# A change to a kernel

A Trainium2 kernel in raw Bass. Each change is traced through the code before it is run; then its result is given, and at the end why.

## The inputs

From the reference program:

~~~python
D_MODEL = 1024
BATCH = 1
SEQ = 256
DEPTH = 2
D_MIX = D_MODEL
S5_WIDTH = D_MIX // 2
S5_GROUP_CH = 16
S5_GROUPS = S5_WIDTH // S5_GROUP_CH
S5_STATE = 64
S5_CHUNK = 128
GLA_WIDTH = D_MIX - S5_WIDTH
GLA_HEADS = 4
GLA_DK = GLA_WIDTH // 2
GLA_HEAD_K = GLA_DK // GLA_HEADS
GLA_HEAD_V = GLA_WIDTH // GLA_HEADS
GLA_GATE_RANK = 16
GLA_GATE_TAU = 16.0
GLA_CHUNK = 64
IN_SPLITS = (S5_WIDTH, S5_WIDTH + GLA_DK, S5_WIDTH + 2 * GLA_DK, S5_WIDTH + 2 * GLA_DK + GLA_WIDTH, S5_WIDTH + 2 * GLA_DK + 2 * GLA_WIDTH)
IN_COLS = S5_WIDTH + 2 * GLA_DK + 2 * GLA_WIDTH + GLA_GATE_RANK
D_FF = 7 * D_MODEL // 2
N_EXPERTS = 8
TOP_K = 2
N_DENSE = (DEPTH + 1) // 2
N_MOE = DEPTH // 2
DN_ALPHA = (2.0 * DEPTH) ** 0.25
DN_BETA = (8.0 * DEPTH) ** -0.25
N_MOD = 6
MOD_STD = 0.1
LN_EPS = 1e-5
RMS_EPS = 1e-6
CHUNK = 64
Q_BLOCK = 128
N_MEM = 256
EPS = 1e-6
DA_HEADS = 4
DA_DIM = 64
DA_VDIM = 2 * DA_DIM
SB_HEADS = 4
SB_DIM = 64
MLA_HEADS = 4
MLA_NOPE = 64
MLA_ROPE = 32
MLA_V = 64
def setup_inputs(seed=0):
    out = dict(first_inputs(seed))
    for name, value in second_inputs(seed + 1).items():
        if name != "x":
            out[name + "_2"] = value
    return out
def setup_inputs(seed=0):
    import zlib
    import numpy as np
    out = dict(_drawn_inputs(seed))
    spreads = {}
    factors = {'mod_b': 2.893,
     's5_lam_re': 64.0,
     's5_lam_im': 40.216,
     's5_log_dt': 4.942,
     's5_b_re': 25.698,
     's5_b_im': 45.076,
     's5_c_re': 8.0,
     's5_c_im': 20.488,
     's5_b_glu': 8.0,
     'gla_b_alpha': 8.0,
     'gla_head_gain': 4.893,
     'moe_b_router': 3.514,
     'mix_norm_g_2': 3.693,
     'da_q_norm_g_2': 8.0,
     'da_k_norm_g_2': 8.0,
     'da_lambda_2': 2.681,
     'da_subln_g_2': 8.0,
     'sb_out_g_2': 8.0,
     'mla_cq_norm_g_2': 8.0,
     'mla_ckv_norm_g_2': 6.389,
     'mla_q_norm_g_2': 8.0,
     'mla_k_norm_g_2': 8.0,
     'mla_out_g_2': 8.0,
     'memx_norm_g_2': 8.0,
     'mem_norm_g_2': 8.0,
     'mem_q_norm_g_2': 8.0,
     'mem_k_norm_g_2': 8.0,
     'ffn_norm_g_2': 3.627}
    for name, (base, spread) in spreads.items():
        noise = np.random.default_rng([zlib.crc32(name.encode()), seed]).standard_normal(out[name].shape)
        drawn = base * np.exp(spread * noise) if base else spread * noise
        out[name] = jnp.asarray(drawn.astype(out[name].dtype))
    for name, factor in factors.items():
        out[name] = (out[name] * factor).astype(out[name].dtype)
    return out
~~~

## The kernel

This version passes the check below. Parts that the changes do not touch are left out, as marked.

~~~python
import math
import numpy as np
import concourse.bass as bass
from concourse import mybir
from contextlib import ExitStack
F32 = mybir.dt.float32
F32R = mybir.dt.float32r
ALU = mybir.AluOpType
ACT = mybir.ActivationFunctionType
AX = mybir.AxisListType
ADD, SUB, MUL, MAX, MIN = ALU.add, ALU.subtract, ALU.mult, ALU.max, ALU.min
D, F, L = 1024, 3584, 2
# ... lines 13 to 17 left out
NCV, CV = 4, 1024
# ... lines 19 to 83 left out
    def then_inc(self, signal, step=None):
        assert self.told is None, (signal.name, step)
        dry = self.eng.e is None
        self.told = (signal, signal.count(step, dry))
        if not dry:
            self.raw.then_inc(signal.sem, signal.by)
        return self
# ... lines 91 to 99 left out
    def wait_ge(self, signal, count, step=None):
        if self.e is not None:
            self.wait(signal, signal.value(count, step))
# ... lines 103 to 159 left out
class Tensor(Engine):
    ordered = False
    def mm(self, o, l, r, start, stop):
        return self.did(lambda: self.e.matmul(o, l, r, start=start, stop=stop))
    def mm3(self, o, ah, al, bh, bl, start, stop):
        self.mm(o, ah, bh, start, False)
        self.mm(o, ah, bl, False, False)
        return self.mm(o, al, bh, False, stop)
# ... lines 168 to 182 left out
        self.parts, self.raw, self.before = [], None, None
class Part:
    def __init__(self, i, load, src, hi, lo, kk, k0, last):
        self.i, self.load, self.src, self.hi, self.lo, self.kk, self.k0, self.last = i, load, src, hi, lo, kk, k0, last
        self.prev, self.both, self.los, self.his, self.pair = None, None, 0, 0, None
class Weights:
# ... lines 189 to 192 left out
        self.hi = signal(name + "weights_hi")
        self.lo = signal(name + "weights_lo")
        self.used = signal(name + "weights_used")
        self.raw_used = signal(name + "raw_weights_used")
        self.raw_added = signal(name + "raw_weights_added")
        self.loads, self.parts, self.of, self.raws = [], [], {}, {}
    def plan(self, key, src, kt, n, raw=None, ring=NCV, both=False):
# ... lines 200 to 202 left out
        for g in range(0, kt, kg):
# ... lines 204 to 216 left out
            kk = min(kn, CV // n)
            for k in range(0, kn, kk):
# ... lines 219 to 225 left out
                hi, lo = self.pairs[at // 2]
# ... lines 227 to 244 left out
    def fetch(self, sp, loads):
        for ld in loads:
            if ld.before is not None:
                if ld.before.raw is not None:
                    sp.wait_ge(*ld.before.raw)
                else:
                    sp.wait_ge(self.lo, ld.before.parts[-1].los)
# ... lines 252 to 254 left out
    def his(self, a, n):
        for p in self.parts[self.next_hi:self.next_hi + n]:
            if p.i and p.his == self.parts[p.i - 1].his:
                continue
            for q in (p, p.pair):
                if q is not None and q.prev is not None:
                    a.wait_ge(self.used, q.prev + 1)
            a.wait_ge(self.landed[p.load.slot], p.load.use)
            if p.both is not None:
                a.act(p.both[1], p.both[0], ACT.Copy).then_inc(self.hi)
            else:
                a.act(p.hi, p.src, ACT.Copy).then_inc(self.hi)
        self.next_hi += n
    def los(self, v, n):
        for p in self.parts[self.next_lo:self.next_lo + n]:
            if p.both is not None:
                v.wait_ge(self.hi, p.his)
                v.tt(p.both[2], p.both[0], p.both[1].bitcast(F32), SUB).then_inc(self.lo)
            elif p.i == 0 or p.los != self.parts[p.i - 1].los:
                v.wait_ge(self.hi, p.his)
                v.tt(p.lo, p.src, p.hi.bitcast(F32), SUB).then_inc(self.lo)
# ... lines 276 to 320 left out
def build(nc, w):
    ctx = ExitStack()
    with ctx:
# ... lines 324 to 336 left out
        HTR = sbr("HTR", 4096).rearrange("p (z n) -> p z n", z=2)
        with nc.sbuf_tensor("WF", [128, 2 * NCV * CV], F32) as WF:
            pass
        WH, WL = sbr("WH", NCV * CV), sbr("WL", NCV * CV)
# ... lines 341 to 350 left out
        with nc.sbuf_tensor("AR", [128, AR_N], F32) as AR:
# ... lines 352 to 358 left out
        PS = ctx.enter_context(nc.psum_tensor("PS", [128, 8, 512], F32))
        scratch = nc.dram_tensor("bias_scratch", (8, 384), F32, kind="Internal").ap()
        HT8 = tuple(HTR[:, z, :].rearrange("p (k n) -> p k n", k=8) for z in range(2))
# ... lines 362 to 372 left out
        def tok(t):
            return slice(t * 128, (t + 1) * 128)
# ... lines 375 to 391 left out
        W = Weights(signal, "", RG, PAIRS)
# ... lines 393 to 402 left out
        def plan_moe(P):
            todo = [(e, n) for e in range(NE) for n in range(7)]
            for j in range(len(todo) + 1):
                if j < len(todo):
                    e, n = todo[j]
                    cs = slice(n * 512, (n + 1) * 512)
# ... lines 409 to 529 left out
        def a_sums_in(a):
            a.wait_ge(sums_v, 0, "clear")
            for group, dsts in zip(SUMS, SUMS_AT):
                for (c, n), at in zip(group, dsts):
                    a.dma(at[0:1, :], w["mod_b"][1:2, c:c + n]).then_inc(sums_in)
        def v_sums(v, i):
            g = i // 4
            v.wait_ge(sums_in, 3)
            for k in (i % 4 * 2, i % 4 * 2 + 1):
                ld = W.of["sums", i, k][0]
                v.wait_ge(W.landed[ld.slot], ld.use)
                for m, at in enumerate(SUMS_AT[g]):
                    x = v.stt(at, ld.dst[:, m, :], sm(24 + k, 1), at, MUL, ADD)
                x.then_inc(W.raw_added)
        def pe_sums(pe, ready):
            pe.wait_ge(*W.of["sums", 3, 7][0].raw)
            ready()
# ... lines 547 to 554 left out
        def pe_row_sums(pe):
            for i, (src, dst, h) in enumerate(ROW_SUMS):
# ... lines 557 to 561 left out
        def v_row_sums(v):
            for i, (src, dst, h) in enumerate(ROW_SUMS):
# ... lines 564 to 574 left out
        def pe_h_mod(pe, r, ready=lambda t: None):
# ... lines 576 to 581 left out
            ready(0)
            for q in range(4):
                turn(q, 0)
            for q in range(4):
                yield
                if q == 0:
                    ready(1)
                turn(q, 1).then_inc(hm_pe, f"q{q}")
        def v_h_mod(v, r, l, isc, then=lambda: None):
# ... lines 591 to 597 left out
            def low(q):
                v.wait_ge(hm_a, r, f"h{q}")
                v.tt(HT8[1][:, 2 * q:2 * q + 2, :], H[:, q % 2, 0:512].rearrange("p (k n) -> p k n", k=2),
                     HT8[0][:, 2 * q:2 * q + 2, :].bitcast(F32), SUB).then_inc(hm_v, f"l{q}")
# ... lines 602 to 605 left out
        def a_h_mod(a, r):
            for q in range(4):
                yield
                a.wait_ge(hm_v, r, f"t{q}")
                a.act(HT8[0][:, 2 * q:2 * q + 2, :], H[:, q % 2, 0:512].rearrange("p (k n) -> p k n", k=2),
                      ACT.Copy).then_inc(hm_a, f"h{q}")
        def pe_project(pe, key, blocks, first, ready, free=lambda j: None):
            ready(2)
            for j, (c0, nb) in enumerate(blocks):
                i = first + j
                banks = (4, 5) if j % 2 == 0 else (6, 7)
                for p in W.of[(*key, j)]:
# ... lines 618 to 622 left out
                    pe.wait_ge(W.lo, p.los)
                    for t in range(2):
                        for k in range(p.kk):
                            kk = p.k0 + k
                            ready(kk)
                            x = pe.mm3(PS[:, banks[t], 0:nb], HT8[0][:, kk, tok(t)], HT8[1][:, kk, tok(t)], p.h3[:, k, :],
                                       p.l3[:, k, :], kk == 0, kk == 7)
                    x.then_inc(W.used)
        def a_project(a, key, blocks, PR, ahead, scale=1.0, ready=lambda: None):
            for j, (c0, nb) in enumerate(blocks):
                parts = W.of[(*key, j)]
                for _ in range(ahead[j]):
                    yield
                    W.his(a, 1)
                yield
                a.wait_ge(W.used, parts[-1].i + 1)
                ready()
                a.act(PR[:, 0, c0:c0 + nb], PS[:, 4 if j % 2 == 0 else 6, 0:nb], ACT.Copy, scale=scale).then_inc(proj_a)
        def v_project(v, key, blocks, PR, ahead, between=lambda j: None, scale=1.0):
            for j, (c0, nb) in enumerate(blocks):
                parts = W.of[(*key, j)]
                for _ in range(ahead[j]):
                    yield
                    W.los(v, 1)
                yield
                v.wait_ge(W.used, parts[-1].i + 1)
# ... lines 649 to 674 left out
        KE = WF[:, 1536:3072].rearrange("p (l n) -> p l n", l=NLEV)
# ... lines 676 to 689 left out
        def pe_gla(pe, l):
            for t in range(2):
                x = pe.tr(PS[0:16, 0, tok(t)], PR1[:, t, 2048:2064], IDN)
# ... lines 693 to 708 left out
            for t in range(2):
                for c in range(2):
                    x = pe.tr(PS[:, 1, t * 256 + c * 128:t * 256 + c * 128 + 128], tA[:, c, tok(t)], IDN)
# ... lines 712 to 714 left out
            for i, (ch, c) in enumerate((ch, c) for ch in range(3) for c in range(2)):
# ... lines 716 to 721 left out
            for c in range(2):
                def scores(i):
# ... lines 724 to 727 left out
                    for lev in range(7):
                        o = PS[:, 1, lev * 128:(lev + 1) * 128] if lev < 4 else PS[:, 2, (lev - 4) * 128:(lev - 3) * 128]
                        kk = KE[p0:p0 + 64, lev, tok(t)] if lev < 6 else kT[p0:p0 + 64, c, tok(t)]
                        qq = QE[p0:p0 + 64, lev, tok(t)] if lev < 6 else qT[p0:p0 + 64, c, tok(t)]
                        x = pe.mm(o, kk, qq, True, True)
                    x.then_inc(gla_pe, f"sc{c}{i}")
                def out(i):
# ... lines 735 to 739 left out
                    for o in range(2):
                        ch = 2 * t + o
                        if ch:
                            if i:
                                pe.wait_ge(gla_pe, l, f"o{c}{i - 1}")
                            x = pe.mm(oo, QB[p0:p0 + 64, o, c, tok(t)], STT[p0:p0 + 64, ch - 1, c, :], False, o == 1)
# ... lines 746 to 768 left out
        def v_gla(v, l):
# ... lines 770 to 806 left out
            for i, (ch, c) in enumerate((ch, c) for ch in range(3) for c in range(2)):
# ... lines 808 to 1025 left out
        def pe_s5_rows(pe):
            yield
            pe.wait_ge(sw_v, 0, "rows")
            for i, row in enumerate((27, 26, 16, 17, 19, 14, 20, 21, 22, 23, 24, 25)):
# ... lines 1030 to 1142 left out
        def pe_s5(pe, l):
# ... lines 1144 to 1153 left out
            for q in range(4):
                for z in range(2):
                    for s in range(4):
                        for j in range(4):
                            r = slice(32 * j, 32 * j + 32)
# ... lines 1159 to 1165 left out
            for q in range(4):
                for j in range(4):
                    i = 4 * q + j
                    hs = slice((4 * j + q) * 64, (4 * j + q) * 64 + 63)
# ... lines 1170 to 1298 left out
        yT, yE, gE = hview(0, 4), tuple(HT8[z][:, 0:4, :] for z in range(2)), tuple(HT8[z][:, 4:8, :] for z in range(2))
        glu_pe, glu_v, glu_a = signal("glu_pe"), signal("glu_v"), signal("glu_a")
        def pe_transposes(pe, src, nb, banks, told, width=128, perm=IDN, rev=False, ready=None):
            for k0 in range(0, nb, 2):
                if ready is not None:
                    ready(k0)
# ... lines 1305 to 1311 left out
        def pair(b, k=2, width=128):
# ... lines 1313 to 1317 left out
        def pe_glu(pe, l):
# ... lines 1319 to 1325 left out
            for p in W.of["glu", l]:
                yield
                pe.wait_ge(W.lo, p.los)
                pe.wait_ge(glu_v, l, "y")
                for o in range(4):
                    for k in range(p.kk):
                        kk = p.k0 + k
                        x = pe.mm3(PS[:, 4 + o, 0:256], p.h3[:, k, o * 128:(o + 1) * 128],
                                   p.l3[:, k, o * 128:(o + 1) * 128], yT[0][:, kk, :], yT[1][:, kk, :], kk == 0, kk == 3)
                x.then_inc(W.used)
# ... lines 1336 to 1339 left out
            for h in range(2):
                for p in W.of["w_out", l, h]:
                    yield
                    pe.wait_ge(W.lo, p.los)
                    if p.k0 < 4:
                        pe.wait_ge(glu_v, l, f"e{p.k0}")
                    for t in range(2):
                        for k in range(p.kk):
                            kk = p.k0 + k
                            x = pe.mm3(PS[:, 2 * t + h, :], HT8[0][:, kk, tok(t)], HT8[1][:, kk, tok(t)], p.h3[:, k, :],
                                       p.l3[:, k, :], kk == 4, kk == 3)
                    x.then_inc(W.used)
        def v_glu(v, l):
# ... lines 1353 to 1355 left out
            for i, k0 in enumerate((0, 2)):
                yield
                v.wait_ge(glu_a, l, f"g{k0}")
                v.tt(gE[1][:, k0:k0 + 2, :], pair(i), gE[0][:, k0:k0 + 2, :].bitcast(F32), SUB).then_inc(glu_v, f"g{k0}")
# ... lines 1360 to 1370 left out
        def a_glu(a, l):
            yield
            a.act(yT[0], Y2, ACT.Copy, scale=0.5).then_inc(glu_a, "y")
            for i, k0 in enumerate((0, 2)):
                yield
                a.wait_ge(glu_pe, l, f"g{k0}")
                a.act(gE[0][:, k0:k0 + 2, :], pair(i), ACT.Copy).then_inc(glu_a, f"g{k0}")
            yield
            a.wait_ge(W.used, W.of["glu", l][-1].i + 1)
# ... lines 1380 to 1389 left out
        def pe_matmul_out(pe, key, src, kt):
            for h in range(2):
                for p in W.of[(*key, h)]:
                    pe.wait_ge(W.lo, p.los)
                    for t in range(2):
                        for k in range(p.kk):
                            kk = p.k0 + k
                            x = pe.mm3(PS[:, 2 * t + h, :], src[0][:, kk, tok(t)], src[1][:, kk, tok(t)], p.h3[:, k, :],
                                       p.l3[:, k, :], kk == 0, kk == kt - 1)
                    x.then_inc(W.used)
# ... lines 1400 to 1404 left out
        def v_ln_sum(v, gt, t, h):
            c = slice(h * 512, (h + 1) * 512)
# ... lines 1407 to 1416 left out
        def v_post_ln(v, r, gt, parts):
            for t in range(2):
                yield
                v.wait_ge(W.used, parts[0].i + 1)
                v_ln_sum(v, gt, t, 0)
            for t in range(2):
                yield
                v.wait_ge(W.used, parts[1].i + 1)
# ... lines 1425 to 1431 left out
            for t in range(2):
                v.tt(to[:, t], X[:, t], GAIN, MUL)
                yield
                x = v.tt(to[:, t], to[:, t], BIAS_LN, ADD)
                if t:
                    x.then_inc(ln_v, "rest")
                yield
        def a_post_ln(a, r):
            yield
            a.act(sm(92, 1), COL[:, 1:2], ACT.Sqrt)
            for t in range(2):
                yield
                a.wait_ge(ln_v, r, f"var{t}")
                a_root(a, t, 1).then_inc(ln_a, f"root{t}")
        def a_ln_rows(a, l, name, after):
            if after is not None:
                a.wait_ge(ln_v, after, "rest")
            for at, x in ((GAIN, "g"), (BIAS_LN, "b")):
                a.dma(at, rowb(w[f"ln_{name}_{x}"][l, :])).then_inc(ln_in)
        def pe_out(pe, l):
            def x():
                yield from pe_glu(pe, l)
                yield from pe_h_mod(pe, 2 * l + 1, lambda t: pe.wait_ge(ln_v, 2 * l, f"n{t}"))
            def jobs():
                yield from pe_s5_jobs(pe, 1, (2, 3), JOBS[:8])
                yield
                pe.wait_ge(glu_a, 0, "t2")
                yield from pe_s5_jobs(pe, 1, (4, 5, 6, 7), JOBS[8:])
            weave(pe, f"out{l}", x=x(), r=once(lambda: pe_second_in(pe)) if l else jobs())
        def v_out(v, l):
            def x():
                yield from v_glu(v, l)
                yield from v_post_ln(v, 2 * l, GTM, [W.of["w_out", l, h][-1] for h in range(2)])
                yield from v_h_mod(v, 2 * l + 1, l, 4)
            def los():
                for _ in range(14):
                    yield
                    W.los(v, 1)
            def jobs():
                yield
                v.wait_ge(glu_v, 0, "e2")
                v_s5_cx(v, 1)
                yield from v_s5_jobs(v, 1, (4, 5, 6, 7), JOBS[8:])
            weave(v, f"out{l}", x=x(), w=los(), r=v_second_in(v) if l else jobs())
        def a_out(a, l):
            def x():
                yield from a_glu(a, l)
                yield from a_post_ln(a, 2 * l)
                yield from a_h_mod(a, 2 * l + 1)
            def his():
                for _ in range(14):
                    yield
                    W.his(a, 1)
            weave(a, f"out{l}", x=x(), w=his(), r=a_second_out(a) if l else a_s5_jobs(a, 1, (2, 3), JOBS[:8]))
        SG = AR[:, 2048:3072].rearrange("p (t n) -> p t n", t=2)
        AC = AR[:, 3072:4096].rearrange("p (t n) -> p t n", t=2)
# ... lines 1488 to 1515 stand in the diff
            for t, hs in ((0, (0, 1)), (1, (0,)), (1, (1,))):
                for p in parts:
                    pe.wait_ge(W.lo, p.los)
                    i = p.k0
                    for h in hs:
                        c = slice(h * 512, (h + 1) * 512)
                        x = pe.mm3(PS[:, t * 2 + h, :], AT[0][:, i, tok(t)], AT[1][:, i, tok(t)], p.h3[:, 0, c], p.l3[:, 0, c],
                                   False, i == 3)
                    if (t, h) == (1, 1):
                        x.then_inc(W.used)
                if (t, h) != (1, 1):
                    x.then_inc(ffn_pe, f"down{t}{h}")
        def v_ffn_ln(v, last):
            v.wait_ge(ffn_pe, 0, "down01")
            for h in range(2):
                v_ln_sum(v, GTF, 0, h)
            v_ln_var(v, 0)
            v.wait_ge(ffn_pe, 0, "down10")
            v_ln_sum(v, GTF, 1, 0)
            v_ln_scale(v, 1, 0, X)
            v.wait_ge(W.used, last.i + 1)
            v_ln_sum(v, GTF, 1, 1)
            v_ln_var(v, 1)
            v_ln_scale(v, 1, 1, X)
        def a_ffn_ln(a):
            roots = a_post_ln(a, 1)
            run(roots, 3)
            W.his(a, 4)
            run(roots)
        def pe_ffn(pe, gate, up, down, nblk, r0, ready, sums=None):
            for n in range(nblk):
                r = r0 + n
                if n:
                    for t in range(2):
                        pe.wait_ge(ffn_a, r - 1, f"sg{t}")
                beside = n == sums
                pe_up(pe, W.of[gate(n)], 4, ready,
                      (lambda: pe_sums(pe, lambda: pe.wait_ge(ffn_v, r - 1, "lo0"))) if beside else None)
                if beside:
                    pe.wait_ge(sums_a, 1)
                if n:
                    for t in range(2):
                        pe.wait_ge(ffn_v, r - 1, f"lo{t}")
                if up is not None:
                    pe_up(pe, W.of[up(n)], 5, ready)
                if n:
                    pe_down(pe, W.of[down(n - 1)], r - 1, n == 1, False)
                if n == 0 and up is None:
                    pe.idle(PS[:, 0, 0:128], KC, 10)
                for t in range(2):
                    pe.wait_ge(ffn_v, r, f"ac{t}")
                    for i in range(4):
                        x = pe.tr(PS[:, 5 + 2 * t, i * 128:(i + 1) * 128], AC[:, t, i * 128:(i + 1) * 128], IDN)
                    x.then_inc(ffn_pe, f"at{t}")
            if up is None:
                pe_down(pe, W.of[down(nblk - 1)], r0 + nblk - 1, False, True)
            else:
                pe_down_ln(pe, W.of[down(nblk - 1)], r0 + nblk - 1)
        def v_ffn(v, up, down, nblk, r0, between=nothing, beside=nothing):
            for n in range(nblk):
                between()
                r = r0 + n
                W.los(v, 4)
                beside(n)
                if up is not None:
                    W.los(v, 4)
                for t in range(2):
# ... lines 1583 to 1585 left out
                    if up is None:
                        v.tt(AC[:, t], SG[:, t], SG[:, t], MUL).then_inc(ffn_v, f"ac{t}")
                    else:
                        v.wait_ge(W.used, W.of[up(n)][-1].i + 1)
                        v.tt(AC[:, t], SG[:, t], PS[:, 5 + 2 * t, :], MUL).then_inc(ffn_v, f"ac{t}")
                if n:
                    W.los(v, 4)
                for t in range(2):
                    v.wait_ge(ffn_a, r, f"hi{t}")
                    v.tt(AT[1][:, :, tok(t)], PS[:, 5 + 2 * t, :].rearrange("p (k n) -> p k n", k=4),
                         AT[0][:, :, tok(t)].bitcast(F32), SUB).then_inc(ffn_v, f"lo{t}")
            if up is None:
                W.los(v, 4)
        def a_ffn(a, gate, up, down, nblk, r0, scale=lambda t: 1.0, ready=lambda: None, beside=nothing):
            for n in range(nblk):
                r = r0 + n
                W.his(a, 4)
                beside(n)
                a.wait_ge(W.used, W.of[gate(n)][-1].i + 1)
                ready()
                for t in range(2):
                    if n:
                        a.wait_ge(ffn_v, r - 1, f"ac{t}")
                    a.act(SG[:, t], PS[:, 4 + 2 * t, :], ACT.Relu if up is None else ACT.Silu,
                          scale=scale(t)).then_inc(ffn_a, f"sg{t}")
                if up is not None:
                    W.his(a, 4)
                if n:
                    W.his(a, 4)
                    a.wait_ge(W.used, W.of[down(n - 1)][-1].i + 1)
                for t in range(2):
                    a.wait_ge(ffn_pe, r, f"at{t}")
                    a.act(AT[0][:, :, tok(t)], PS[:, 5 + 2 * t, :].rearrange("p (k n) -> p k n", k=4),
                          ACT.Copy).then_inc(ffn_a, f"hi{t}")
            if up is None:
                W.his(a, 4)
# ... lines 1622 to 1630 left out
        def a_second_in(a):
            a.dma(SMALL[0:32, 16:24], w["rel_bias_2"][:, :]).then_inc(gc_in)
            for i, n in enumerate(("mix_norm_g", "memx_norm_g", "ffn_norm_g", "mem_norm_g")):
                a.dma(CB[16 * i:16 * i + 16, 256:384], w[n + "_2"].rearrange("l (j p) -> (l j) p", p=128)).then_inc(gc_in)
            for i, n in enumerate(("da_q_norm_g", "da_k_norm_g")):
# ... lines 1636 to 1664 left out
        def pe_router(pe):
            pe.wait_ge(rt_v, 0, "rw")
            for t in range(2):
                for k in range(8):
                    x = pe.mm3(PS[:, t, 0:8], HT8[0][:, k, tok(t)], HT8[1][:, k, tok(t)], RWR[0][:, k, :], RWR[1][:, k, :],
# ... lines 1670 to 1677 left out
        def v_router(v):
            one8 = COL[:, 1:2].broadcast_to([128, 8])
            lg, mx, gt_, eq, cs, ex = (AR[:, 8528 + i * 8:8536 + i * 8] for i in range(6))
            for t in range(2):
# ... lines 1682 to 1686 left out
                v.scan(cs, one8, eq)
                v.red(sm(280, 1), gt_, ADD)
                v.ts(cs, cs, sm(280, 1), 2.0, ADD, ALU.is_le)
                v.tt(eq, eq, cs, MUL)
# ... lines 1691 to 1726 left out
        def pe_moe(pe, P, s_pe, s_v, s_a):
# ... lines 1728 to 1741 left out
            def put_back(e):
                u = e % 2
                pe.wait_ge(s_a, e, "gm0")
                for t in range(2):
                    x = pe.tr(PS[:, 2, tok(t)], PP[:, u, t], IDN)
                x.then_inc(s_pe, "pb")
            def up(parts, b, u):
                for pair in zip(parts[::2], parts[1::2]):
                    pe.wait_ge(P.hi, pair[0].his)
                    for p in pair:
                        for k in range(p.kk):
                            kk = p.k0 + k
                            for z in range(2):
                                pe.mm(PS[:, b, :], HE[z][:, u, kk, :], p.h3[:, k, :], kk == 0 and z == 0, False)
                    pe.wait_ge(P.lo, pair[0].los)
                    for p in pair:
                        for k in range(p.kk):
                            kk = p.k0 + k
                            x = pe.mm(PS[:, b, :], HE[0][:, u, kk, :], p.l3[:, k, :], False, kk == 7)
                        x.then_inc(P.used)
            def scatter(e, t):
                u = e % 2
                pe.wait_ge(s_a, e, "pt")
                for h in range(2):
                    c = slice(h * 512, (h + 1) * 512)
# ... lines 1767 to 1771 left out
                    pe.mm(PS[:, 2 + h, :], PT[:, u, tok(t)], DE[0][:, c], True, False)
                    pe.mm(PS[:, 2 + h, :], PT[:, u, tok(t)], DE[1][:, c], False, True).then_inc(s_pe, f"sc{t}{h}")
            def scatter_last():
                e, u = NE - 1, (NE - 1) % 2
                pe.wait_ge(s_a, e, "pt")
                for h in range(2):
                    yield
                    c = slice(h * 512, (h + 1) * 512)
                    pe.wait_ge(s_v, e, f"de{h}")
                    pe.wait_ge(s_v, e - 1, f"acc1{h}")
                    for t in range(2):
                        pe.mm(PS[:, 2 + 2 * t + h, :], PT[:, u, tok(t)], DE[0][:, c], True, False)
                        pe.mm(PS[:, 2 + 2 * t + h, :], PT[:, u, tok(t)], DE[1][:, c], False, True).then_inc(s_pe, f"sc{t}{h}")
            def down_last(j):
                for h in range(2):
                    c = slice(h * 512, (h + 1) * 512)
                    for p in P.of[("moe_down", *todo[j])]:
                        pe.wait_ge(P.lo, p.los)
                        pe.wait_ge(s_v, j, "at")
                        i = p.k0
                        x = pe.mm3(PS[:, h, :], EAT[0][:, j % 2, i, :], EAT[1][:, j % 2, i, :], p.h3[:, 0, c], p.l3[:, 0, c],
                                   False, i == 3)
                        if h:
                            x.then_inc(P.used)
                    if h == 0:
                        x.then_inc(s_pe, "dn0")
            def down(j):
                e, n = todo[j]
                parts = P.of["moe_down", e, n]
                cs = [slice(h * 512, (h + 1) * 512) for h in range(2)]
                for pair in zip(parts[::2], parts[1::2]):
                    pe.wait_ge(P.hi, pair[0].his)
# ... lines 1804 to 1807 left out
                    for p in pair:
                        i = p.k0
                        for z in range(2):
                            for h in range(2):
                                pe.mm(PS[:, h, :], EAT[z][:, j % 2, i, :], p.h3[:, 0, cs[h]], n == 0 and i == 0 and z == 0, False)
                    pe.wait_ge(P.lo, pair[0].los)
                    for p in pair:
                        i = p.k0
                        for h in range(2):
                            x = pe.mm(PS[:, h, :], EAT[0][:, j % 2, i, :], p.l3[:, 0, cs[h]], False, n == 6 and i == 3)
                        x.then_inc(P.used)
# ... lines 1819 to 1821 left out
            for j, (e, n) in enumerate(todo):
# ... lines 1823 to 1849 left out
        def v_moe(v, P, s_pe, s_v, s_a, part, beside=nothing):
# ... lines 1851 to 1864 left out
            def scatter(e, t):
                for h in range(2):
                    c = slice(h * 512, (h + 1) * 512)
# ... lines 1868 to 1870 left out
            def gate(e, h):
                c = slice(h * 512, (h + 1) * 512)
                if e == LAST and h == 0:
                    v.wait_ge(s_pe, 0, "dn0")
                else:
                    v.wait_ge(P.used, P.of["moe_down", e, 6][-1].i + 1)
                v.tt(GATED[:, c], PS[:, h, :], GTF[:, c], MUL).then_inc(s_v, f"gate{h}")
            def result(e, h, src):
                c = slice(h * 512, (h + 1) * 512)
# ... lines 1880 to 1891 left out
            def add_last(t, h):
                c = slice(h * 512, (h + 1) * 512)
                v.wait_ge(s_pe, LAST, f"sc{t}{h}")
                v.stt(ACC[:, t, c], PS[:, 2 + 2 * t + h, :], CW[:, LAST, t:t + 1], ACC[:, t, c], MUL, ADD)
            def last():
# ... lines 1897 to 1913 left out
            for j, (e, n) in enumerate(todo):
                u = j % 2
                P.los(v, 2)
                if j:
                    low(j - 1)
                P.los(v, 6 if j else 2)
                v.wait_ge(s_a, j, "sg")
                v.wait_ge(P.used, P.of["moe_up", e, n][-1].i + 1)
# ... lines 1922 to 1926 left out
                P.los(v, 4)
# ... lines 1928 to 1937 left out
            return last
        def v_moe_over(v):
            v.cp(KEPT[:, 0:1024], PS[:, 0:2, :].rearrange("p b n -> p (b n)"))
            v.cp(KEPT[:, 1024:1536], PTR.bitcast(F32))
            OW.los(v, 4)
# ... lines 1943 to 1947 left out
        def a_moe(a, P, s_pe, s_v, s_a, part, beside=nothing):
# ... lines 1949 to 1958 left out
            def gathered(e, g):
                if e >= 2:
                    a.wait_ge(P.used, P.of["moe_up", e - 2, 6][-1].i + 1)
                a.act(HE[0][:, e % 2, g * 4:g * 4 + 4, :], GM[:, g], ACT.Copy).then_inc(s_a, f"he{g}")
            def evacuate(j):
                if j >= 2:
                    a.wait_ge(P.used, P.of[("moe_down", *todo[j - 2])][-1].i + 1)
# ... lines 1966 to 1972 left out
            def results(e):
                if e:
                    a.wait_ge(s_pe, e - 1, "sc11")
                for h in range(2):
                    yield
                    c = slice(h * 512, (h + 1) * 512)
# ... lines 1979 to 1981 left out
                    else:
                        a.wait_ge(P.used, P.of["moe_down", e, 6][-1].i + 1)
# ... lines 1984 to 1989 left out
            for j, (e, n) in enumerate(todo):
                u = j % 2
                more = e + 1 < NE
                P.his(a, 2)
                if j:
                    evacuate(j - 1)
                P.his(a, 4 if j else 2)
                a.wait_ge(P.used, P.of["moe_gate", e, n][-1].i + 1)
# ... lines 1998 to 2000 left out
                if j:
                    P.his(a, 2)
                P.his(a, 2)
                if n in (3, 4) and more:
                    modulate(e + 1, n - 3, (0, 1))
                P.his(a, 2)
# ... lines 2007 to 2018 left out
        def overflow(eng, key, program):
# ... lines 2020 to 2036 left out
            if eng.e is None:
# ... lines 2038 to 2063 left out
        def a_rms(a, ready, r, key, told, n, at):
            a.wait_ge(ready, r, key)
            a_root(a, at, 2 * n).then_inc(told, key)
        def v_rms_end(v, ready, r, key, x, n, d, gain, st, at):
            v.wait_ge(ready, r, key)
# ... lines 2069 to 2073 left out
        def pe_norm(pe, r, ready, banks=(4, 5, 6, 7)):
            for i, k0 in enumerate(range(0, 8, 2)):
                yield
                ready(i)
# ... lines 2078 to 2082 left out
        def v_norm(v, r, gain, banks=(4, 5, 6, 7)):
            for i, k0 in enumerate(range(0, 8, 2)):
                yield
                v.wait_ge(nt_a, r - 1, f"nh{i}")
                for k in range(2):
                    x = v.stt(HT8[1][:, k0 + k, :], PS[:, banks[i], k * 256:(k + 1) * 256], gain[:, k0 + k:k0 + k + 1],
                              HT8[0][:, k0 + k, :].bitcast(F32), MUL, SUB)
# ... lines 2090 to 2098 left out
        def a_norm(a, r, gain, banks=(4, 5, 6, 7)):
            for i, k0 in enumerate(range(0, 8, 2)):
                yield
                a.wait_ge(nt_pe, r - 1, f"np{i}")
                for k in range(2):
                    x = a.act(HT8[0][:, k0 + k, :], PS[:, banks[i], k * 256:(k + 1) * 256], ACT.Copy, scale=gain[:, k0 + k:k0 + k + 1])
# ... lines 2105 to 2124 left out
        def pe_second(pe, l, moe_rest):
            if l == 0:
                yield from moe_rest
                yield from pe_h_mod(pe, 4, lambda t: pe.wait_ge(ln_v, 3, f"n{t}"))
                ready = lambda k: pe.wait_ge(hm_v, 4, f"l{k // 2}")
            else:
# ... lines 2131 to 2134 left out
                ready = lambda k: pe.wait_ge(nt_v, 3 * l - 1, f"nl{k // 2}")
            yield from pe_project(pe, ("w_in2", l), BLOCKS2, FIRST[2 + l], ready,
                                  lambda j: pe.wait_ge(mm_a, l, "v") if j == 1 else None)
        def v_second(v, l, moe_rest):
            if l == 0:
# ... lines 2140 to 2148 left out
                yield from v_h_mod(v, 4, 0, 1, lambda: W.los(v, 1))
# ... lines 2150 to 2164 left out
        def a_second(a, l, moe_rest):
            rows = a_rows2(a, l)
            if l == 0:
# ... lines 2168 to 2170 left out
                for n in (2, 1, 1):
                    yield
                    W.his(a, n)
# ... lines 2174 to 2180 left out
            columns = a_project(a, ("w_in2", l), BLOCKS2, PR2, AHEAD2, scale=rstd(0), ready=lambda: a.wait_ge(nt_v, 3 * l, "rs"))
# ... lines 2182 to 2216 left out
        def pe_attend(pe, r, s_pe, s_v, s_a, qf, kf, wdt_of, v_of, sb_, tb, ob, E, A_T):
            for t in range(2):
                wdt = wdt_of(t)
                for i, m in enumerate(ORDER):
# ... lines 2221 to 2253 left out
        def v_attend(v, r, s_pe, s_v, s_a, st, wdt_of, hcol, mask, sb_, tb, ob, A_T, scale=None):
            mx, su = sm(st, 4), sm(st + 16, 4)
            for t in range(2):
# ... lines 2257 to 2264 left out
                if scale is None:
# ... lines 2266 to 2285 left out
        def a_attend(a, r, s_pe, s_v, s_a, st, wdt_of, sb_, tb, E, A_T, scale=None):
            mx, su = sm(st, 4), sm(st + 16, 4)
            for t in range(2):
# ... lines 2289 to 2294 left out
                for i in range(4):
                    a.act(E[:, i, 0:wdt], PS[:, sb_[i // 2], (i % 2) * wdt:(i % 2 + 1) * wdt], ACT.Exp, bias=mx[:, i:i + 1],
                          scale=1.0 if scale is None else sm(scale + 4 * t + ORDER[i], 1),
# ... lines 2298 to 2311 left out
        def pe_diff(pe, l):
# ... lines 2313 to 2317 left out
            for z, part in ((0, "q"), (1, "k")):
                if z:
                    yield
                pe_transposes(pe, PR2[:, :, z * 512:(z + 1) * 512], 4, ((0, 1), (2, 0))[z], lambda k0: (da_pe, f"t{part}{k0}"),
                              ready=(lambda k0: pe.wait_ge(da_v, l, "tq0") if k0 else None) if z else None)
            for t in range(2):
                wdt = 128 * (t + 1)
                per = 2 if t else 4
                for z in range(2):
# ... lines 2327 to 2338 left out
                    for i in range(4):
                        m = 2 * i + z
                        o = PS[:, i // per, (i % per) * wdt:(i % per + 1) * wdt]
                        pe.mm(o, head64(DQT)(m, tok(t)), head64(DKT)(m, slice(0, wdt)), True, False)
# ... lines 2343 to 2367 left out
        def v_diff(v, l):
# ... lines 2369 to 2389 left out
            v.ts(DQT[:, 0:2, :], pair(0), G_DA[:, l:l + 1], None, MUL).then_inc(da_v, "tq0")
            yield
            v.wait_ge(da_pe, l, "tk0")
            v.cp(DKT[:, 0:2, :], pair(2)).then_inc(da_v, "tk0")
# ... lines 2394 to 2431 left out
        def a_diff(a, l):
# ... lines 2433 to 2444 left out
            a.act(DQT[:, 2:4, :], pair(1), ACT.Copy, scale=G_DA[:, l:l + 1]).then_inc(da_a, "tq2")
            yield
            a.wait_ge(da_pe, l, "tk2")
            a.act(DKT[:, 2:4, :], pair(0), ACT.Copy).then_inc(da_a, "tk2")
# ... lines 2449 to 2474 left out
        KEYS_FREE = ((moe_v, 0, "gate0"), (moe_v, 8 * 7 - 1, "at")), ((ffn_v, 14, "lo0"), (ffn_v, 14, "lo1"))
        def pe_keys(pe, l):
# ... lines 2477 to 2491 left out
            for ld in W.of["mem_kv", l]:
                for t in range(2):
                    for k0 in (0, 2):
# ... lines 2495 to 2498 left out
                        for k in (k0, k0 + 1):
                            x = pe.mm(PS[:, 6 + t, :], METR[:, ld.g + k, tok(t)], ld.dst[:, k, :], ld.g + k == 0, ld.g + k == 7)
# ... lines 2501 to 2508 left out
        def v_keys(v, l):
# ... lines 2510 to 2524 left out
            v.cp(KMT, pair(2)).then_inc(mm_v, "kt")
# ... lines 2526 to 2557 left out
        Z, LG, CS, SAT = (WF[:, 1024 * i:1024 * i + 1024].rearrange("p (m n) -> p m n", m=4) for i in range(2, 6))
# ... lines 2559 to 2611 left out
        def v_stick(v, l):
            yield
            v.wait_ge(W.used, W.of["w_in2", l, B_SV][-1].i + 1)
            v.wait_ge(sb_pe, l, "q")
            v.cp(BQT, pair(4)).then_inc(sb_v, "q")
            yield
            v.wait_ge(sb_pe, l, "k")
            v.cp(BKT, pair(3)).then_inc(sb_v, "k")
# ... lines 2620 to 2622 left out
            for t in range(2):
                wdt = 128 * (t + 1)
                zz, lg, cs = Z[:, :, 0:wdt], LG[:, :, 0:wdt], CS[:, :, 0:wdt]
# ... lines 2626 to 2634 left out
                v.tt(cs, cs, zz, ADD).then_inc(sb_v, f"e{t}")
# ... lines 2636 to 2696 left out
        def pe_latent(pe, l):
# ... lines 2698 to 2704 left out
            for t in range(2):
# ... lines 2706 to 2715 left out
                pe.mm(PS[:, 3, :], ckT[:, 0, tok(t)], UKV, True, True).then_inc(la_pe, f"ukv{t}")
# ... lines 2717 to 2720 left out
            for z, part in ((0, "q"), (1, "k")):
                if z:
                    yield
                pe_transposes(pe, KQ[:, z], 4, ((5, 6), (7, 5))[z], lambda k0: (la_pe, f"t{part}{k0}"), width=96,
                              ready=(lambda k0: pe.wait_ge(la_v, l, "tq0") if k0 else None) if z else None)
# ... lines 2726 to 2733 left out
        def v_latent(v, l):
# ... lines 2735 to 2782 left out
            v.ts(LQT[0:96, 0:2, :], pair(5, width=96), 96.0 ** -0.5, None, MUL).then_inc(la_v, "tq0")
            yield
            v.wait_ge(la_pe, l, "tk0")
            v.cp(LKT[0:96, 0:2, :], pair(7, width=96)).then_inc(la_v, "tk0")
# ... lines 2787 to 2790 left out
        def a_latent(a, l):
# ... lines 2792 to 2808 left out
            a.act(LQT[0:96, 2:4, :], pair(6, width=96), ACT.Copy, scale=96.0 ** -0.5).then_inc(la_a, "tq2")
            yield
            a.wait_ge(la_pe, l, "tk2")
            a.act(LKT[0:96, 2:4, :], pair(5, width=96), ACT.Copy).then_inc(la_a, "tk2")
# ... lines 2813 to 2817 left out
        def v_heads(v, r, nb, dst, banks):
            for i, k0 in enumerate(range(0, nb, 2)):
                v.wait_ge(cat_a, r, f"h{nb}{k0}")
                v.tt(dst[1][:, k0:k0 + 2, :], pair(banks[i]), dst[0][:, k0:k0 + 2, :].bitcast(F32), SUB).then_inc(cat_v, f"l{nb}{k0}")
        def a_heads(a, r, nb, dst, banks):
            for i, k0 in enumerate(range(0, nb, 2)):
                a.wait_ge(cat_pe, r, f"p{nb}{k0}")
                a.act(dst[0][:, k0:k0 + 2, :], pair(banks[i]), ACT.Copy).then_inc(cat_a, f"h{nb}{k0}")
        def v_add(v, parts):
            for h in range(2):
                v.wait_ge(W.used, parts[h].i + 1)
# ... lines 2829 to 2837 left out
        def pe_memory(pe, l):
            for p in W.of["mem_q", l]:
                pe.wait_ge(W.lo, p.los)
                for t in range(2):
                    for k in range(p.kk):
                        kk = p.k0 + k
                        pe.wait_ge(nt_v, 3 * l, f"nl{kk // 2}")
                        x = pe.mm3(PS[:, t, 0:256], HT8[0][:, kk, tok(t)], HT8[1][:, kk, tok(t)], p.h3[:, k, :], p.l3[:, k, :],
                                   kk == 0, kk == 7)
                x.then_inc(W.used)
# ... lines 2848 to 2881 left out
        def v_memory(v, l):
            W.los(v, 2)
            v.wait_ge(W.used, W.of["mem_q", l][-1].i + 1)
# ... lines 2885 to 2891 left out
            v.cp(MQT, pair(2)).then_inc(ma_v, "qT")
# ... lines 2893 to 2917 left out
        def a_memory(a, l):
            W.his(a, 2)
            a.wait_ge(W.used, W.of["mem_q", l][-1].i + 1)
# ... lines 2921 to 3015 left out
        def pe_program(pe):
            pe.wait_ge(consts_in, 1)
            weave(pe, "start", p=pe_first(pe), r=pe_s5_first(pe))
            for l in range(L):
# ... lines 3020 to 3028 left out
                else:
                    pe_router(pe)
                    last = pe_moe(pe, W, moe_pe, moe_v, moe_a)
# ... lines 3032 to 3049 left out
        def v_program(v):
# ... lines 3051 to 3064 left out
            for l in range(L):
# ... lines 3066 to 3077 left out
                else:
# ... lines 3079 to 3081 left out
                    last = v_moe(v, W, moe_pe, moe_v, moe_a, 0, lambda e, n: run(rest, 1) if n == 5 else None)
# ... lines 3083 to 3097 left out
        def a_program(a):
# ... lines 3099 to 3107 left out
            for l in range(L):
# ... lines 3109 to 3118 left out
                else:
                    a_router(a)
                    last = a_moe(a, W, moe_pe, moe_v, moe_a, 0,
# ... lines 3122 to 3209 left out
~~~

## The check

Each version is built for the chip and then run in the instruction-level simulator with its race detector on. The run must end, and the outputs must be finite and agree with the reference within bounds. A version can fail by a data race, a semaphore race, a deadlock, NaN or inf, wrong values, a read of memory that it has not written, or a refusal by the build. The simulator fills memory that was never written with NaN and refuses most reads of bytes that still belong to an earlier tile. The race detector takes semaphore waits and drains, with what follows from them, as order. Queue order serves between TensorE's matmuls and transposes, except in the row-tile case below; on another engine it does not order a compute instruction's write after an earlier compute instruction's read, whatever the distance. It also counts as data races, when nothing orders them, two engines on one PSUM bank and 32-partition quadrant, reads included; two matmuls from different row tiles of one tiling mode into one bank and quadrant; and two Pool instructions in which different Q7 cores both read or both write the same 16 partitions, the cores being counted from each operand's start partition. A wait on an engine's compute instruction covers its earlier compute instructions. Most reads of SBUF or PSUM bytes last written under another tensor's name are refused, padding included.

## Change 1, to the kernel above

~~~diff
--- before.py
+++ after.py
@@ -1488,28 +1488,43 @@
         AT = [ATR[:, z * 1024:(z + 1) * 1024].rearrange("p (k n) -> p k n", k=4) for z in range(2)]
         ffn_pe, ffn_v, ffn_a = signal("ffn_pe"), signal("ffn_v"), signal("ffn_a")
         def pe_up(pe, parts, b0, ready, mid=None):
-            for j, p in enumerate(parts):
-                if j == 2 and mid is not None:
+            for j, pair in enumerate(parts[i:i + 2] for i in range(0, len(parts), 2)):
+                if j == 1 and mid is not None:
                     mid()
-                pe.wait_ge(W.lo, p.los)
-                for t in range(2):
-                    for k in range(p.kk):
-                        kk = p.k0 + k
-                        ready(kk)
-                        x = pe.mm3(PS[:, b0 + 2 * t, :], HT8[0][:, kk, tok(t)], HT8[1][:, kk, tok(t)], p.h3[:, k, :],
-                                   p.l3[:, k, :], kk == 0, kk == 7)
-                x.then_inc(W.used)
+                for p in pair:
+                    pe.wait_ge(W.hi, p.his)
+                    for t in range(2):
+                        for k in range(p.kk):
+                            kk = p.k0 + k
+                            ready(kk)
+                            for z in range(2):
+                                pe.mm(PS[:, b0 + 2 * t, :], HT8[z][:, kk, tok(t)], p.h3[:, k, :], kk == 0 and z == 0, False)
+                for p in pair:
+                    pe.wait_ge(W.lo, p.los)
+                    for t in range(2):
+                        for k in range(p.kk):
+                            kk = p.k0 + k
+                            x = pe.mm(PS[:, b0 + 2 * t, :], HT8[0][:, kk, tok(t)], p.l3[:, k, :], False, kk == 7)
+                    x.then_inc(W.used)
         def pe_down(pe, parts, r, first, last):
-            for p in parts:
-                pe.wait_ge(W.lo, p.los)
-                i = p.k0
-                for t in range(2):
-                    pe.wait_ge(ffn_v, r, f"lo{t}")
-                    for h in range(2):
-                        c = slice(h * 512, (h + 1) * 512)
-                        x = pe.mm3(PS[:, t * 2 + h, :], AT[0][:, i, tok(t)], AT[1][:, i, tok(t)], p.h3[:, 0, c], p.l3[:, 0, c],
-                                   first and i == 0, last and i == 3)
-                x.then_inc(W.used)
+            cs = [slice(h * 512, (h + 1) * 512) for h in range(2)]
+            for pair in (parts[i:i + 2] for i in range(0, len(parts), 2)):
+                for p in pair:
+                    pe.wait_ge(W.hi, p.his)
+                    i = p.k0
+                    for t in range(2):
+                        pe.wait_ge(ffn_v, r, f"lo{t}")
+                        for z in range(2):
+                            for h in range(2):
+                                pe.mm(PS[:, t * 2 + h, :], AT[z][:, i, tok(t)], p.h3[:, 0, cs[h]], first and i == 0 and z == 0,
+                                      False)
+                for p in pair:
+                    pe.wait_ge(W.lo, p.los)
+                    i = p.k0
+                    for t in range(2):
+                        for h in range(2):
+                            x = pe.mm(PS[:, t * 2 + h, :], AT[0][:, i, tok(t)], p.l3[:, 0, cs[h]], False, last and i == 3)
+                    x.then_inc(W.used)
         def pe_down_ln(pe, parts, r):
             for t in range(2):
                 pe.wait_ge(ffn_v, r, f"lo{t}")
~~~

### Trace

1. The hunks in order.
- `pe_up`: parts are taken two at a time. All products with `p.h3` for the pair run behind `W.hi`, then the products with `p.l3` behind `W.lo`. `mid` moves from `j == 2` (parts) to `j == 1` (pairs). Banks b0 and b0+2; buffers `HT8`, WH, WL; semaphores `W.hi`, `W.lo`, `W.used`.
- `pe_down`: the same split. Banks 0 to 3, buffer `AT`, wait `ffn_v` "lo{t}".
- `pe_down_ln` stands as context and is not altered.

2. Which parts does `pe_up` visit? `kk = min(kn, CV // n)` with n = 512 gives at most 1024 // 512 = 2 k-tiles per part. Eight k-tiles give four parts: k0 = 0, 2, 4, 6. The generator yields (0,1), then (2,3). `mid()` runs before the second pair, after parts 0 and 1 have finished in issue order, as before. The generator's `i` has its own scope. In `pe_down` the assignment `i = p.k0` therefore does not disturb it.

3. Are the sums complete? The old `mm3` gave ah·bh, ah·bl and al·bh. The new z loop gives `HT8[0]`·h3 and `HT8[1]`·h3, and the second loop gives `HT8[0]`·l3. The same three products appear for kk = 0..7 and t = 0, 1. Only the fp32 accumulation order differs. For `pe_down`, `AT[0]`·h3, `AT[1]`·h3 and `AT[0]`·l3 appear for i = 0..3, t and h. Closed.

4. Start flags. In `pe_up`, bank 4 gets start at t=0, kk=0, z=0, and bank 6 at t=1, kk=0, z=0. Every later write has start False. The Trainium skill, in its PSUM page, says a matmul that opens a group clears the bits of its whole bank over the quadrants it writes. Here each output owns its bank, and no second start follows in the group.

In `pe_down`, with first True, the starts are at i=0, z=0 in banks 0, 1, 2, 3, once each. With first False none starts, so block sums keep adding. Stop falls on kk==7 or i==3 in the lo loop, the last write to each bank. Closed.

5. Can PE read `p.h3` before ACT writes it? `a.act(p.hi, p.src, ACT.Copy).then_inc(self.hi)` is the writer, and `pe.wait_ge(W.hi, p.his)` stands before the read. Where one ACT instruction covers two parts, `p.his == self.parts[p.i - 1].his` skips the second, and PE waits for the shared count. DVE also reads the hi half for `los`; these two SBUF readers, PE and DVE, do not conflict. WL is still read only after `pe.wait_ge(W.lo, p.los)`. Closed.

6. Does a ring half get overwritten too early? `a.wait_ge(self.used, q.prev + 1)` guards the next hi write. Part 0's `W.used` increment is on its last lo matmul, which PE issues after all hi matmuls of both parts. The Trainium skill's TensorE page says matmuls complete in program order, so the increment covers the hi reads. The next lo write waits for the hi count, which follows the same guard. Closed.

7. Can waiting for a whole pair's hi halves deadlock? With NCV = 4 slots, part i needs part i-4 used. Holding parts 0 and 1 unused while waiting for part 1's hi needs only part -3. For the second pair, part 3 needs part -1. All lie earlier on PE. A paired guard on `p.pair` also reaches back to the preceding ring turn. Closed so far as the printed ring shows.

8. Block order, at n=0, n=1 and the last. PE does gate(n), up(n), down(n-1). ACT does `W.his(a, 4)`, waits for the gate's last use, writes SG, then does its further `W.his` calls. DVE does `W.los(v, 4)` twice, then AC, then for n > 0 `W.los` again. PE's up waits for ACT and DVE work that needs at most the finished gate or earlier PE work. PE's down waits for DVE work that needs the finished up. At n=0 down is absent. With up None, the trailing `W.his(a, 4)` and `W.los(v, 4)` come after the last block. There is no cycle.

9. Could `W.hi` be met by a different increment? It is incremented only in `his`, by ACT, in part order. PE's MoE code, called with P = W, already waits on that signal by count (`pe.wait_ge(P.hi, pair[0].his)`). The new waits follow the same monotone part counts. Closed.

10. The removed early `W.lo` wait also ordered PE after older DVE work. Does the new early matmul meet a DVE reader of its bank? For n > 0, gate writes banks 4 and 6, last read by the ACT SG copies; `pe.wait_ge(ffn_a, r - 1, f"sg{t}")` closes that. Up writes 5 and 7 after `ffn_v` "lo{t}", the DVE read of those banks. Down writes 0 to 3 after the same waits. `idle` in bank 0 comes after the gate's lo waits, which remain.

11. At n=0 the question is sharper. `v_norm` by default reads banks 4, 5, 6, 7, bank 6 at i = 2, and signals "nl{i}". The new gate touches bank 6 in part 0 at t=1, after `ready(0)` and `ready(1)` only. If a caller's `ready(k)` waits only for "nl{k // 2}" with those banks, the DVE read of bank 6 for nl2 would be ordered by no printed wait. ACT's own read of bank 6 would be covered by the hi count if `W.his` follows `a_norm`.

The calls that give `pe_ffn` its `ready`, and the banks passed to the norm before it, are left out. For the dense block, the banks behind `turn(q, ...)` and the S5 readers' last waits are also left out. This stays open, and no failure is shown by the printed lines.

12. `mid` and the sums. `pe_sums` waits for `W.of["sums", 3, 7][0].raw` and for ffn_v "lo0" of r-1. DVE reaches `beside(n)` after `W.los(v, 4)`. Those four los need the four hi halves, which need only older uses. Parts 0 and 1 have had their lo waits when `mid` runs, as before. `pe.wait_ge(sums_a, 1)` still follows. Closed.

13. Operands: each new `pe.mm` takes the slices of the old `mm3`, 128 partitions and 512 columns, so one bank and no new row tile. Each `x` given `then_inc` is a fresh lo matmul, so `assert self.told is None` holds.

14. Forecast: arithmetic, flags, ring reuse and slot order all close. The riskiest access is the first gate block's early write to banks 4 and 6 without the DVE-side lo wait. Its protection rests on `ready` and on the earlier phases' banks. For later blocks the sg waits close it. A pass is slightly favoured; a PSUM race at n=0 is the chief alternative.

Verdict before the run: it passes the check (chance of passing: 57 in 100).

### Result

The version passed the check.

## Why change 1 passed

A near version failed with a data race:

~~~text
RaceCondition: Single-core race (core 0)
READ(WH) without proper synchronization with prior op WRITE(WH) which is Activation instruction #145, but this READ is only synchronized with Activation instructions through #144.
Prior Instruction I-26266 : ACT Activation wait:S[weights_hi]>=32 out=[dt.float32r@WH_set:[[4096, 128], [1, 1024]]] in=[dt.float32@RG_set+1024:[[10240, 128], [1, 1024]], 0, 1, 0] func=ActivationFunctionType.Copy  update:S[weights_hi]++1
[cut]
~~~

From that version to this one:

~~~diff
--- before.py
+++ after.py
@@ -1489,9 +1489,9 @@
         ffn_pe, ffn_v, ffn_a = signal("ffn_pe"), signal("ffn_v"), signal("ffn_a")
         def pe_up(pe, parts, b0, ready, mid=None):
-            for j, pair in enumerate(zip(parts[::2], parts[1::2])):
+            for j, pair in enumerate(parts[i:i + 2] for i in range(0, len(parts), 2)):
                 if j == 1 and mid is not None:
                     mid()
-                pe.wait_ge(W.hi, pair[0].his)
                 for p in pair:
+                    pe.wait_ge(W.hi, p.his)
                     for t in range(2):
                         for k in range(p.kk):
@@ -1500,6 +1500,6 @@
                             for z in range(2):
                                 pe.mm(PS[:, b0 + 2 * t, :], HT8[z][:, kk, tok(t)], p.h3[:, k, :], kk == 0 and z == 0, False)
-                pe.wait_ge(W.lo, pair[0].los)
                 for p in pair:
+                    pe.wait_ge(W.lo, p.los)
                     for t in range(2):
                         for k in range(p.kk):
@@ -1509,7 +1509,7 @@
         def pe_down(pe, parts, r, first, last):
             cs = [slice(h * 512, (h + 1) * 512) for h in range(2)]
-            for pair in zip(parts[::2], parts[1::2]):
-                pe.wait_ge(W.hi, pair[0].his)
+            for pair in (parts[i:i + 2] for i in range(0, len(parts), 2)):
                 for p in pair:
+                    pe.wait_ge(W.hi, p.his)
                     i = p.k0
                     for t in range(2):
@@ -1519,6 +1519,6 @@
                                 pe.mm(PS[:, t * 2 + h, :], AT[z][:, i, tok(t)], p.h3[:, 0, cs[h]], first and i == 0 and z == 0,
                                       False)
-                pe.wait_ge(W.lo, pair[0].los)
                 for p in pair:
+                    pe.wait_ge(W.lo, p.los)
                     i = p.k0
                     for t in range(2):
~~~

The easiest place to break is the second part of a pair. `p.h3` is now read without the old `W.lo` wait in front. That wait used to cover it, because `los` itself runs `v.wait_ge(self.hi, p.his)` before writing the low half. What keeps the version right is `pe.wait_ge(W.hi, p.his)` inside `for p in pair:`, with `pe.wait_ge(W.lo, p.los)` likewise per part.

The near version waited once, on `pair[0].his`. `his` skips a part only when its count equals its predecessor's; otherwise each part has its own ACT copy and increment. The message shows this: the read of WH needs Activation #145 but is ordered only through #144, one copy short. The #145 copy fills 1024 columns and increments `weights_hi` by 1. The read is cut, so whether it stands in `pe_up` or `pe_down` is not named; likely it is a second part's `p.h3`.

The rule, from the message, is that a wait covers only the counted copy and earlier ones. The skill page agrees that engines synchronize only through semaphores. The MoE `up` and `down` keep the pair wait; likely one copy fills both halves there (`p.both`), but that plan is left out.

On a chip. No chip run of this version is shown, and a pass in the simulator leaves that open.

The trace in hindsight. Step 5 decided it: it names the hi copy as the writer, and `pe.wait_ge(W.hi, p.his)` before each read, shared counts included. It covers the `p.both` copy, which also increments `W.hi`, only as one ACT instruction over two parts, without naming its line. Step 2 rests on `kn`, which is left out, though the four-part calls `W.his(a, 4)` and `W.los(v, 4)` fit it. Steps 6 and 7 rest on ring lines partly left out, step 9 on no hidden increment. Step 11's doubt about bank 6 in the first gate block is settled for the checked run only: no PSUM race was reported there. The lines that order it remain unprinted.

To carry over. When a consumer's wait is moved from a later product to an earlier one and items are grouped, compare the count waited on with the count of every item read in the group, not only the first.
